# A change to a kernel

A Trainium2 kernel in raw Bass. Each change is traced through the code before it is run; then its result is given, and at the end why.

## The inputs

From the reference program:

~~~python
D_MODEL = 1024
BATCH = 1
SEQ = 256
DEPTH = 2
N_META = 16
N_A_LAYERS = DEPTH // 2
N_B_LAYERS = DEPTH - N_A_LAYERS
N_HEADS = 8
HEAD_DIM = D_MODEL // N_HEADS
N_KV_HEADS = 2
GROUP = N_HEADS // N_KV_HEADS
ROPE_THETA = 500000.0
IDX_HEADS = 4
IDX_DIM = 64
INDEX_TOPK = 256
Q_BLOCK = 128
PEER_HEADS = 8
PEER_QUERY_DIM = 256
PEER_HALF = PEER_QUERY_DIM // 2
N_KEYS = 128
N_EXPERTS = N_KEYS * N_KEYS
PEER_TOPK = 16
PEER_CHUNK = 128
RMS_EPS = 1e-6
A_Q = N_HEADS * HEAD_DIM
A_K = N_KV_HEADS * HEAD_DIM
A_V = N_KV_HEADS * HEAD_DIM
A_QI = IDX_HEADS * IDX_DIM
A_KI = IDX_DIM
A_WI = IDX_HEADS
A_COLS = A_Q + A_K + A_V + A_QI + A_KI + A_WI
A_SPLITS = [A_Q, A_Q + A_K, A_Q + A_K + A_V, A_Q + A_K + A_V + A_QI, A_Q + A_K + A_V + A_QI + A_KI]
kernel_name = "yoco_dsa_stickbreak_peer_meta"
_drawn_inputs = setup_inputs
def setup_inputs(seed: int = 0) -> dict:
    key = jax.random.key(seed)
    ks = jax.random.split(key, 20)
    f32 = jnp.float32
    hd = N_HEADS * HEAD_DIM
    def nrm(k, shape, scale):
        return jax.random.normal(k, shape, f32) * scale
    def gain(k, shape):
        return 1.0 + 0.02 * jax.random.normal(k, shape, f32)
    return {
        "x": nrm(ks[0], (BATCH, SEQ, D_MODEL), 1.0),
        "meta_tokens": nrm(ks[1], (N_META, D_MODEL), 1.0),
        "a_norm": gain(ks[2], (N_A_LAYERS, D_MODEL)),
        "a_w_in": nrm(ks[3], (N_A_LAYERS, D_MODEL, A_COLS), D_MODEL ** -0.5),
        "a_q_norm": gain(ks[4], (N_A_LAYERS, HEAD_DIM)),
        "a_k_norm": gain(ks[5], (N_A_LAYERS, HEAD_DIM)),
        "a_w_o": nrm(ks[6], (N_A_LAYERS, hd, D_MODEL), hd ** -0.5),
        "kv_norm": gain(ks[7], (D_MODEL,)),
        "kv_w": nrm(ks[8], (D_MODEL, 2 * N_KV_HEADS * HEAD_DIM), D_MODEL ** -0.5),
        "b_norm": gain(ks[9], (N_B_LAYERS, D_MODEL)),
        "b_w_q": nrm(ks[10], (N_B_LAYERS, D_MODEL, hd), D_MODEL ** -0.5),
        "b_w_o": nrm(ks[11], (N_B_LAYERS, hd, D_MODEL), hd ** -0.5),
        "ffn_norm": gain(ks[12], (DEPTH, D_MODEL)),
        "peer_w_q": nrm(ks[13], (DEPTH, D_MODEL, PEER_HEADS * PEER_QUERY_DIM), D_MODEL ** -0.5),
        "peer_subkeys": nrm(ks[14], (DEPTH, 2, N_KEYS, PEER_HALF), PEER_HALF ** -0.5),
        "peer_u": nrm(ks[15], (DEPTH, N_EXPERTS, D_MODEL), D_MODEL ** -0.5),
        "peer_v": nrm(ks[16], (DEPTH, N_EXPERTS, D_MODEL), 0.1),
    }
def setup_inputs(seed=0):
    import zlib
    import numpy as np
    out = dict(_drawn_inputs(seed))
    spreads = {}
    factors = {'a_q_norm': 8.0, 'a_k_norm': 8.0, 'kv_norm': 4.544, 'b_norm': 8.0, 'ffn_norm': 5.525}
    for name, (base, spread) in spreads.items():
        noise = np.random.default_rng([zlib.crc32(name.encode()), seed]).standard_normal(out[name].shape)
        drawn = base * np.exp(spread * noise) if base else spread * noise
        out[name] = __import__('jax').numpy.asarray(drawn.astype(out[name].dtype))
    for name, factor in factors.items():
        out[name] = (out[name] * factor).astype(out[name].dtype)
    return out
~~~

## The kernel

This version passes the check below. Parts that the changes do not touch are left out, as marked.

~~~python
from contextlib import ExitStack
import concourse.bass as bass
from concourse import mybir
F32 = mybir.dt.float32
U32 = mybir.dt.uint32
ALU = mybir.AluOpType
ACT = mybir.ActivationFunctionType
AX = mybir.AxisListType
P = 128
D = 1024
KC = D // P
META = 16
TILES = 3
NT = [META, P, P]
OFF = [0, META, META + P]
T = META + 2 * P
KEYS = [META, META + P, T]
HEADS = 8
KV = 2
GROUP = HEADS // KV
IDX_HEADS = 4
TOPK = 64
Q_COLS = HEADS * 128
# ... lines 24 to 26 left out
SEL = 16
# ... lines 28 to 30 left out
EPS = 1e-6
NEG = -1.0e30
MASKED = -3.0e38
TAKEN = -3.4e38
TAKEN_BELOW = -3.2e38
WB = 6
RING = 8
LAG = 13
TAIL = (9, 11, 13, 15)
XC = META + P
class Chain:
    def __init__(self, eng, sem):
        self.eng, self.sem, self.n = eng, sem, 0
# ... lines 44 to 48 left out
    def do(self, ins):
        self.mark(ins)
        self.need()
def build(nc, x, meta, a_norm, a_w_in, a_q_norm, a_k_norm, a_w_o, kv_norm, kv_w, b_norm, b_w_q, b_w_o,
# ... lines 53 to 55 left out
    with ExitStack() as ctx:
        def sb(name, cols, dt=F32, rows=P):
            return ctx.enter_context(nc.sbuf_tensor(name, [rows, cols], dt))
        def sem(name):
            return ctx.enter_context(nc.semaphore(name))
        bank = ctx.enter_context(nc.psum_tensor("banks", [P, 8, 512], F32))
        arena = sb("arena", 16 * D)
        ring = arena[:, :].rearrange("p (k d) -> p k d", d=D)
        w_r = arena[:, 0:KC * (A_COLS - Q_COLS)].rearrange("p (c n) -> p c n", n=A_COLS - Q_COLS)
# ... lines 65 to 70 stand in the diff
        xT = x1_t[:, :].rearrange("p (c n) -> p c n", n=XC)
# ... lines 72 to 74 left out
        QT = qt_t[:, :].rearrange("p (s m n) -> p s m n", s=2, n=XC)
        qm_t = sb("meta_queries_T", 2 * P)
        QM = qm_t[:, :].rearrange("p (c m) -> p c m", c=2)
        s_t = sb("scores", 9 * 2 * P)
        S0 = s_t[:, :].rearrange("p (h k) -> p h k", k=2 * P)
        xr_t = sb("x_rows", TILES * D)
        XR = xr_t[:, :].rearrange("p (i d) -> p i d", d=D)
        dg_t = sb("diagonals", 16 * P)
        DG = dg_t[:, :].rearrange("p (k m) -> p k m", m=P)
# ... lines 84 to 88 left out
        SC, WK = e_t[:, 0:T], e_t[:, T:2 * T]
        R4 = r_t.rearrange("p (h k) -> p h k", k=T)
# ... lines 91 to 97 left out
        oT = [a[:, :].rearrange("p (h n) -> p h n", h=HEADS) for a in o_t]
# ... lines 99 to 107 stand in the diff
        V = V_t[:, :].rearrange("p (i d) -> p i d", d=256)
# ... lines 109 to 114 left out
        WI = WI_t[:, :].rearrange("p (i h) -> p i h", i=TILES)
        BIAS = sb("bias", T)
        BIAS0 = sb("bias_T0", META)
        LATER = sb("later", T + 1)
# ... lines 119 to 126 left out
        skT = skT_t[:, :].rearrange("p (m k) -> p m k", k=P)
        ident = sb("ident", P)
        ones = sb("ones", 1)
        iota16 = sb("iota16", SEL)
        XS = sb("select_tokens", P)
        XSEL = sb("tokens_of_rows", META)
# ... lines 133 to 139 left out
        pick = sb("pick", SEL, U32)
# ... lines 141 to 146 left out
        GE = sb("gate_exp", SEL)
        GS = sb("gate_sum", 2)
        GA = [sb(f"gates{p}", SEL) for p in range(4)]
        DOT = [sb(f"dots{p}", SEL) for p in range(2)]
# ... lines 151 to 154 left out
        RT = sb("roots", 11)
# ... lines 156 to 161 stand in the diff
        s_small = sem("s_small")
        s_rope = sem("s_rope")
# ... lines 164 to 169 stand in the diff
        s_constp = sem("s_constp")
# ... lines 171 to 175 left out
        s_rstd = sem("s_rstd")
        s_xh = sem("s_xh")
        s_xhT = sem("s_xhT")
        s_xT = sem("s_xT")
        s_proj = sem("s_proj")
        s_pj = sem("s_pj")
        s_pjd = sem("s_pjd")
        s_hms = sem("s_hms")
        s_hroot = sem("s_hroot")
        s_roped = sem("s_roped")
        s_qkT = sem("s_qkT")
        s_qk = sem("s_qk")
        s_ix = sem("s_ix")
        s_qkd = sem("s_qkd")
        s_idx = sem("s_idx")
        s_relu = sem("s_relu")
# ... lines 192 to 200 left out
        s_PTd = sem("s_PTd")
        s_pv = sem("s_pv")
        s_oT = sem("s_oT")
        s_wo = sem("s_wo")
        s_res = sem("s_res")
# ... lines 206 to 209 left out
        s_S = sem("s_S")
# ... lines 211 to 222 left out
        NORM = {("a", 1): 0, ("a", 0): 1, ("a", 2): 2, ("f0", 1): 3, ("f0", 0): 4, ("f0", 2): 5,
                ("b", 0): 6, ("b", 1): 7, ("f1", 1): 8, ("b", 2): 9, ("f1", 2): 10}
        XTC = [2, 4, 6, 8, 10, 12, 14, 18, 20, 24, 26]
        GAIN = {"a": 0, "kv": 1, "b": 2, "f0": 3, "f1": 4}
        PARTS = {p: n + 1 for n, p in enumerate(((1, "x"), (0, "x"), (0, "k"), (1, "k"), (1, "qa"), (1, "qb"),
                                                 (2, "x"), (2, "k"), (2, "q"), (0, "q")))}
        EVICTED = {p: n + 1 for n, p in enumerate(((1, "x"), (0, "x"), (1, "qa"), (1, "qb"), (2, "x"), (2, "q"), (0, "q")))}
# ... lines 230 to 233 left out
        WITH_Q = {(1, "qa"): 1, (1, "qb"): 2, (2, "q"): 3, (0, "q"): 4}
        KEPT = {"x": 1, "k": 2, (2, "x"): 3, (2, "k"): 4}
        ATT = {(0, 1): 0, (0, 0): 1, (0, 2): 2, (1, 1): 3, (1, 2): 4}
        STEPS = {(0, 1): 0, (0, 2): 24, (1, 1): 48, (1, 2): 84}
# ... lines 238 to 242 left out
        EVENTS = {}
# ... lines 244 to 247 left out
        SCORES = {}
        for _l, _i, _n in ((0, 1, 4), (0, 2, 4), (0, 0, 1), (1, 1, 4), (1, 2, 4)):
# ... lines 250 to 256 stand in the diff
            return 2 - 2 * g + j if (l, i) == (0, 1) else (0, 4, 5)[j]
# ... lines 258 to 264 left out
        def weights_at(l, i, g):
            return XH[:, :].rearrange("p (j m) -> p j m", m=512) if (l, i, g) == (0, 1, 1) else PT
# ... lines 267 to 271 left out
        def first_block(l, i, kind):
            at = {"wo": 0, "pq": 8} if l == 0 else {"kv": 0, "bq": 4, "wo": 12, "pq": 20}
            return STEPS[l, i] + at[kind]
        GROUPS = ([(0, 1, j) for j in range(8)] + [(0, 0, 0)] + [(0, 2, j) for j in range(8)] +
                  [(1, 1, j) for j in range(8)] + [(1, 2, j) for j in range(8)])
        NG = len(GROUPS)
        ROUTE_STEPS = 9
# ... lines 279 to 285 stand in the diff
            return [(k, name, l, i, g) for k, name in zip(slots, ("logits", "soft_a", "soft_b", "turn", "turned", "pv"))] + \
                ([(slots[2] + 1, "soft_c", l, i, g), (slots[2] + 2, "soft_d", l, i, g)] if l else [])
        def norm_work(k, kind, i):
            return [(k, "norm", kind, i), (k + 1, "xhT", kind, i), (k + 2, "xT", kind, i)]
        def blocks_work(name, what, blocks, slots):
# ... lines 291 to 309 stand in the diff
                    blocks_work("kv", (i,), range(0, 4), (24, 26, 28, 30)) +
# ... lines 311 to 327 left out
        def _(sp):
# ... lines 329 to 351 left out
            for b, (kind, m) in enumerate(STREAM):
                if b >= WB:
                    sp.wait_ge(s_wbu, b - WB + 1)
                if b == STEPS[1, 1]:
# ... lines 356 to 362 stand in the diff
            sp.wait_ge(s_out, 32)
        @block.gpsimd
        def _(pool):
# ... lines 366 to 390 left out
            def u_rows_of(n, k):
                if k == 0:
                    pool.wait_ge(s_ids, n + 1)
                    if n == 0:
                        pool.wait_ge(s_proj, PARTS[2, "k"])
                if 16 * n + k >= RING:
# ... lines 397 to 404 stand in the diff
            for s in range(16 * NG + LAG):
# ... lines 406 to 410 left out
        def _(act):
            c = Chain(act, s_actc)
            A = act.activation
            def norm(kind, i):
# ... lines 415 to 428 left out
                act.wait_ge(s_rstd, k + 1)
                A(XH[:n, :], hx[:n, i, :], ACT.Copy, scale=RS[:n, k:k + 1]).then_inc(s_xh, 1)
            def project(i, part):
# ... lines 432 to 438 stand in the diff
                    for h in range(4):
# ... lines 440 to 445 left out
                ins.then_inc(s_pj, 1)
# ... lines 447 to 453 stand in the diff
                if part in ("qa", "qb"):
                    src = bank[:, 4 if part == "qa" else 5, :].rearrange("p (h n) -> p h n", n=n)
# ... lines 456 to 459 left out
            def select(i):
                n, keys = NT[i], KEYS[i]
                act.wait_ge(s_idx, i)
                if i == 1:
                    src = bank[:n, 0:2, :].rearrange("p b (t k) -> p t b k", k=256)[:, :, :, :keys]
                    A(R4[:n, :, :keys].rearrange("p (t b) k -> p t b k", b=2), src, ACT.Relu, scale=IDX_SCALE).then_inc(s_relu, 1)
                else:
                    A(R4[:n, 0:3, :keys], bank[:n, 0:3, :keys], ACT.Relu, scale=IDX_SCALE)
                    A(R4[:n, 3, :keys], bank[:n, 6, :keys], ACT.Relu, scale=IDX_SCALE).then_inc(s_relu, 1)
            def soft(l, i, g):
                n, keys, t = NT[i], KEYS[i], ATT[l, i]
                u = 2 * t + g
                act.wait_ge(s_e1, u + 1)
                if l == 0:
                    z = logits_at(l, i, g)[:n, :, :keys]
                    A(z, z, ACT.Exp).then_inc(s_e2, 1)
                else:
                    c.do(A(E4[:n, :, :keys], E4[:n, :, :keys], ACT.Exp, scale=-1.0))
                    A(E4[:n, :, :keys], E4[:n, :, :keys], ACT.Ln, bias=1.0).then_inc(s_e2, 1)
            def soft_d(l, i, g):
                n, keys, u = NT[i], KEYS[i], 2 * ATT[l, i] + g
                act.wait_ge(s_e3, u - 6 + 1)
                A(L[:n, :, :keys], L[:n, :, :keys], ACT.Exp).then_inc(s_probb, 1)
            def turned(l, i, g):
# ... lines 484 to 489 stand in the diff
                A(oT[i][:, GROUP * g:GROUP * (g + 1), :],
                  bank[:, pv_bank(l, i, g), :GROUP * n].rearrange("p (h n) -> p h n", n=n), ACT.Copy).then_inc(s_oT, 1)
            def pq(l, i, m):
                if m % 4 < 3:
                    return
                q, e, se = m // 4, EVENTS[l, i, "pq", m // 4], SCORES[l, i, m // 4]
                w = XC if (l, i) == (0, 2) else P
                b = 2 + 2 * (e % 2)
# ... lines 498 to 503 stand in the diff
                A(QT[:, q % 2, :, 0:w].rearrange("p (b m) n -> p b m n", b=2), src, ACT.Copy).then_inc(s_ev, 1)
            def scores(l, i, q):
                se = SCORES[l, i, q]
                act.wait_ge(s_s, se + 1)
                if i == 0:
                    A(S0[:, 8, :], bank[:, 0, 0:2 * P], ACT.Copy).then_inc(s_S, 1)
                    return
# ... lines 511 to 517 stand in the diff
                e = EVENTS[1, i, "kv", 0]
                act.wait_ge(s_wbu, first_block(1, i, "kv") + 4)
# ... lines 520 to 524 left out
            def bq(i, m):
                if m % 4 < 3:
                    return
                e = EVENTS[1, i, "bq", m // 4]
# ... lines 529 to 535 stand in the diff
            project(1, "x")
# ... lines 537 to 542 left out
            qk(1, "qa")
# ... lines 544 to 559 stand in the diff
            def gelu(n, half):
                a = slice(8 * half, 8 * half + 8)
                act.wait_ge(s_dots, 16 * n + 8 * half + 8)
# ... lines 563 to 565 left out
            def diagonals(n, half):
                act.wait_ge(s_act, 2 * n + half + 1)
                w, own = (P, ident) if GROUPS[n][1] else (META, XSEL)
                for k in range(8 * half, 8 * half + 8):
# ... lines 570 to 582 stand in the diff
# ... lines 583 to 597 left out
        def _(dve):
# ... lines 599 to 654 left out
            def project(i):
                n, b = NT[i], PBANK[i, "k"]
                dve.wait_ge(s_proj, PARTS[i, "k"])
                dve.tensor_copy(PJ[i, "k"][:n, 8:10, :], bank[:n, b, 0:256].rearrange("p (b d) -> p b d", d=P))
                dve.tensor_copy(V[:n, i, :], bank[:n, b, 256:512]).then_inc(s_pjd, 1)
            def index(i):
                n, pj, a = NT[i], PJ[i, "x"], 0 if i else 4
                dve.wait_ge(s_pj, EVICTED[i, "x"])
# ... lines 663 to 669 stand in the diff
                if part == "k":
                    dve.wait_ge(s_pjd, COPIED[i])
# ... lines 672 to 693 stand in the diff
                dve.tensor_copy(qiT[i][:, :, :], bank[:, b, 0:256].rearrange("p (h n) -> p h n", n=P))
                if i == 1:
                    dve.tensor_copy(kiT[:, 0:META], bank[:, b, 384:400])
# ... lines 697 to 722 stand in the diff
                    dve.wait_ge(s_PTp, u + 1)
                    for j in range(i):
                        kn = NT[j]
                        ins = dve.tensor_copy(weights_at(l, i, g)[:kn, j, :GROUP * n], bank[:kn, turn_bank(l, i, g, j), :GROUP * n])
                    ins.then_inc(s_PTd, 1)
# ... lines 728 to 771 left out
            def res(l, i, m):
# ... lines 773 to 775 left out
# ... lines 776 to 782 stand in the diff
                norm("a", i)
# ... lines 784 to 796 left out
            k_out(1)
# ... lines 798 to 825 stand in the diff
                elif p == 1:
# ... lines 827 to 879 left out
            def fin(n):
                l, i = ENDS[n]
                dve.wait_ge(s_vused, 16 * n + 16 - (len(TAIL) if n == NG - 1 else 0))
# ... lines 883 to 888 stand in the diff
                    slot = k % RING
                    dve.wait_ge(s_ld[slot], 16 * (2 * n + k // RING + 1))
# ... lines 891 to 911 left out
        def _(pe):
            mm = pe.matmul
            def put(dst, src):
                return pe.transpose(dst, src, ident[:src.shape[0], :src.shape[0]])
# ... lines 916 to 918 left out
            for m in range(4):
                ins = put(bank[:, 1, P * m:P * m + P], sk_rows[:, m, :])
# ... lines 921 to 933 stand in the diff
                src, o = (xT, META) if i == 1 else (xT2, META if i else 0)
                if chunks[0] == 0:
# ... lines 936 to 938 left out
                    elif part in ("qa", "qb"):
                        pe.wait_ge(s_relu, 1)
# ... lines 941 to 950 stand in the diff
                    if cc % 4 == 0 and (i, part) in ((1, "x"), (0, "k"), (1, "qa"), (1, "qb")):
                        pe.wait_ge(s_win[2 * ("x", "k", "qa", "qb").index(part) + cc // 4], 16)
                    cols = [(0, 512), (512, 1024)] if part == "q" else [(1792, 1856)] if (i, part) == (0, "x") else [PCOLS[part]]
# ... lines 954 to 959 stand in the diff
                pe.wait_ge(s_ix, INDEXED[0 if i == 1 else 2])
                b = 2 if i == 1 else 6
                if i == 2:
                    pe.wait_ge(s_pjd, COPIED[0])
                for m in range(3):
                    ins = put(bank[:, b, P * m:P * m + P], PJ[i, "x"][:, 12 + m, :])
                if i == 1:
                    ins = put(bank[:, b, 384:400], PJ[0, "x"][:META, 14, :])
# ... lines 968 to 975 stand in the diff
                        a = 256 + META * m
                        ins = put(bank[:, b, a:a + META], PJ[0, "k"][:META, 8 + m, :])
                ins.then_inc(s_qkT, 1)
# ... lines 979 to 986 stand in the diff
                for h in range(h0, h1):
# ... lines 988 to 995 stand in the diff
                for h in range(IDX_HEADS):
                    r = slice(64 * (h % 2), 64 * (h % 2) + 64)
                    dst = bank[:n, h % 2, 256 * (h // 2):256 * (h // 2) + keys] if i == 1 else bank[:n, (0, 1, 2, 6)[h], :keys]
                    ins = mm(dst, qiT[i][r, h // 2, :], kiT[r, :keys], start=True, stop=True)
                ins.then_inc(s_idx, 1)
            def logits(l, i, g):
                n, keys = NT[i], KEYS[i]
                if (l, i) == (0, 1):
                    pe.wait_ge(s_qk, WITH_Q[1, "qb" if g else "qa"])
                    if g == 0:
                        pe.wait_ge(s_pjd, COPIED[1])
# ... lines 1007 to 1012 stand in the diff
                for h in range(GROUP):
                    ins = mm(logit_banks(l, i, g)[:, h, :], qT[i][:, GROUP * g + h, :], kT[:, g, :keys], start=True, stop=True)
                ins.then_inc(s_logit, 1)
            def turn(l, i, g):
                n, u = NT[i], 2 * ATT[l, i] + g
                if l == 0:
                    pe.wait_ge(s_prob, u + 1)
                else:
                    pe.wait_ge(s_probb, u - 6 + 1)
                for j in range(i + 1):
                    for h in range(GROUP):
                        ins = put(bank[:, turn_bank(l, i, g, j), h * n:h * n + n],
                                  logits_at(l, i, g)[:n, h, OFF[j]:OFF[j] + P])
                ins.then_inc(s_PTp, 1)
            def pv(l, i, g):
                n, u = NT[i], 2 * ATT[l, i] + g
                pe.wait_ge(s_PT, u + 1)
                if i:
                    pe.wait_ge(s_PTd, PTD[l, i] + g + 1)
                for j in range(i + 1):
                    kn = NT[j]
# ... lines 1034 to 1040 stand in the diff
            def two_banks(e):
                if e >= 2:
                    pe.wait_ge(s_ev, e - 1)
                return 2 + 2 * (e % 2)
# ... lines 1045 to 1050 stand in the diff
                    pe.wait_ge(s_res, WO_CHUNK[l, i] + 1)
# ... lines 1052 to 1061 left out
            def pq(l, i, m):
                o, w = (0, META + P) if (l, i) == (0, 2) else (META, P)
# ... lines 1064 to 1071 stand in the diff
                        a = w * (q % 2)
                        ins = mm(bank[:, to + q // 2, a:a + w], ws[:, k, P * q:P * q + P], xT[:, cc, o:o + w],
                                 start=cc == 0 and q % 2 == 0, stop=cc == KC - 1, skip_group_check=True)
                ins.then_inc(s_wbu, 1)
            def scores(l, i, q):
# ... lines 1077 to 1087 stand in the diff
                    ins = mm(bank[:, m, :], XS[:META, :], XH[:META, 512 * m:512 * m + 512], start=True, stop=True)
                ins.then_inc(s_xr0, 1)
            def kv(i, m):
# ... lines 1091 to 1132 left out
            project(1, "qb", range(4, 8))
# ... lines 1134 to 1164 stand in the diff
                w, slot = (P if i else META), RING + k % RING
# ... lines 1166 to 1188 left out
    cols = []
# ... lines 1190 to 1193 left out
    return np.ascontiguousarray(np.concatenate(cols, axis=1).astype(np.float32))
# ... lines 1195 to 1209 left out
~~~

## The check

Each version is built for the chip and then run in the instruction-level simulator with its race detector on. The run must end, and the outputs must be finite and agree with the reference within bounds. A version can fail by a data race, a semaphore race, a deadlock, NaN or inf, wrong values, a read of memory that it has not written, or a refusal by the build. The simulator fills memory that was never written with NaN and refuses most reads of bytes that still belong to an earlier tile. The race detector takes semaphore waits and drains, with what follows from them, as order. Queue order serves between TensorE's matmuls and transposes, except in the row-tile case below; on another engine it does not order a compute instruction's write after an earlier compute instruction's read, whatever the distance. It also counts as data races, when nothing orders them, two engines on one PSUM bank and 32-partition quadrant, reads included; two matmuls from different row tiles of one tiling mode into one bank and quadrant; and two Pool instructions in which different Q7 cores both read or both write the same 16 partitions, the cores being counted from each operand's start partition. A wait on an engine's compute instruction covers its earlier compute instructions. Most reads of SBUF or PSUM bytes last written under another tensor's name are refused, padding included.

## Change 1, to the kernel above

~~~diff
--- before.py
+++ after.py
@@ -65,6 +65,7 @@
         w_q = arena[:, 8 * D:8 * D + KC * Q_COLS].rearrange("p (c n) -> p c n", n=Q_COLS)
         wb_t = sb("weight_blocks", WB * D)
         wb = wb_t[:, :].rearrange("p (s c n) -> p s c n", s=WB, n=512)
+        wb1 = wb_t[:, :].rearrange("p (s c n) -> p s c n", s=WB, n=256)
         hx_t = sb("residual", TILES * D)
         hx = hx_t[:, :].rearrange("p (i d) -> p i d", d=D)
         x1_t = sb("x_norm_T", KC * XC)
@@ -99,9 +100,9 @@
         oT = [oT[0], oT[1], oT[1]]
         PJ = {1: s_t[:, 0:1920], 0: xr_t[:, 0:1920], 2: re_t[:, 256:2176]}
         PJ = {(i, part): a for i, a in PJ.items() for part in ("x", "k", "qa", "qb")}
-        PJ[0, "q"], PJ[2, "q"] = xr_t[:, 0:Q_COLS], xr_t[:, 2 * D:2 * D + Q_COLS]
+        PJ[0, "q"], PJ[2, "q"], PJ[2, "k"] = xr_t[:, 0:Q_COLS], xr_t[:, 2 * D:2 * D + Q_COLS], s_t[:, D:D + 1280]
         PJ = {k: a.rearrange("p (b d) -> p b d", d=P) for k, a in PJ.items()}
-        JUNK, TMPX = DG[:, 0:8, :], dg_t[:, D:D + 160]
+        JUNK, JUNKQ, TMPX = DG[:, 0:8, :], DG[:, 8:16, :], dg_t[:, D:D + 160]
         XH = sb("x_norm", D)
         grow = sb("ffn_gain_row", D)
         V_t = sb("values", TILES * 256)
@@ -156,6 +157,7 @@
         RS = sb("rstd", 11)
         nt_ = sb("newton", 1)
         hs = sb("head_sums", 40)
+        hs0 = sb("head_sums0", 40)
         red = sb("reductions", 24)
         m8 = sb("max8", 8)
         s_x = [sem(f"s_x{i}") for i in range(TILES)]
@@ -164,6 +166,10 @@
         s_win = [sem(f"s_win{c}") for c in range(8)]
         s_wb = [sem(f"s_wb{k}") for k in range(WB)]
         s_wbu = sem("s_wbu")
+        s_wqu = sem("s_wqu")
+        s_h0 = sem("s_h0")
+        s_h0s = sem("s_h0s")
+        s_h0S = sem("s_h0S")
         s_ev = sem("s_ev")
         s_grow = sem("s_grow")
         s_const = sem("s_const")
@@ -250,7 +256,7 @@
             for _q in range(_n):
                 SCORES[_l, _i, _q] = len(SCORES)
         WO_CHUNK = {(0, 1): 0, (0, 2): 2, (1, 1): 4, (1, 2): 6}
-        PBANK = {(1, "x"): 3, (0, "x"): 7, (0, "k"): 6, (1, "k"): 2, (1, "qa"): 0, (1, "qb"): 1, (2, "x"): 7, (2, "k"): 6,
+        PBANK = {(1, "x"): 3, (0, "x"): 7, (0, "k"): 6, (1, "k"): 2, (1, "qa"): 0, (1, "qb"): 1, (2, "x"): 7, (2, "k"): 7,
                  (2, "q"): 6, (0, "q"): 6}
         PCOLS = {"x": (1536, A_COLS), "k": (1024, 1536), "qa": (0, 512), "qb": (512, 1024)}
         def turn_bank(l, i, g, j):
@@ -279,7 +285,7 @@
         ROUTE_AT = {}
         for _m in range(1, NG):
             for _p in range(ROUTE_STEPS):
-                _at = max(16 * (_m - 1) - 3, 0) + _p
+                _at = (15 if _m == 2 else max(16 * (_m - 1) - 3, 0)) + _p
                 ROUTE_AT.setdefault(divmod(_at, 16), []).append((_m, _p))
         ENDS = {7: (0, 1), 8: (0, 0), 16: (0, 2), 24: (1, 1), 32: (1, 2)}
         def half_work(l, i, g, slots):
@@ -291,19 +297,22 @@
             return [(k, name, *what, m) for m, k in zip(blocks, slots, strict=True)]
         def attention_a():
             wo, pq = ("wo", (0, 2)), ("pq", (0, 2))
-            return (blocks_work("pq", (0, 1), range(8, 16), (9, 10, 11, 12, 13, 14, 15, 16)) +
-                    [(12, "scores", 0, 1, 2), (16, "scores", 0, 1, 3)] +
-                    [(17, "qk", 2, "q"), (18, "qkT", 2, "q"), (19, "qk_out", 2, "q"),
-                     (20, "qk", 0, "q"), (21, "qkT", 0, "q"), (22, "qk_out", 0, "q")] +
+            return ([(2, "pj", 2, "q"), (9, "pj", 0, "q")] +
+                    [(k, "pick", 2, range(r, r + 1)) for k, r in zip((9, 10, 11, 12), range(4, 8))] +
+                    blocks_work("pq", (0, 1), range(4, 8), (10, 11, 12, 13)) + [(14, "scores", 0, 1, 1)] +
+                    [(15, "qk_a", 2, "q"), (15, "qk", 2, "q"), (17, "qk_b", 2, "q"), (18, "qkT", 2, "q"), (18, "qk_out", 2, "q"),
+                     (17, "qk_a", 0, "q"), (17, "qk", 0, "q"), (19, "qk_b", 0, "q"), (20, "qkT", 0, "q"), (20, "qk_out", 0, "q")] +
+                    blocks_work("pq", (0, 1), range(8, 12), (15, 17, 19, 21)) + [(23, "scores", 0, 1, 2)] +
                     half_work(0, 0, 0, (24, 24, 24, 25, 25, 26)) + half_work(0, 0, 1, (27, 27, 27, 28, 28, 29)) +
                     half_work(0, 2, 0, (31, 31, 33, 35, 37, 38)) + half_work(0, 2, 1, (40, 40, 42, 44, 46, 47)) +
-                    blocks_work(*wo, range(0, 4), (48, 51, 53, 56)) + [(58, "res", 0, 2, 0)] +
-                    blocks_work(*wo, range(4, 8), (59, 61, 64, 67)) + [(69, "res", 0, 2, 1)] +
-                    norm_work(70, "f0", 0) + [(71, "xrow0"), (72, "xrow", 0, 0)] +
-                    norm_work(72, "f0", 2) + [(74, "xrow", 0, 2)] +
-                    blocks_work(*pq, range(16), (75, 77, 79, 81, 83, 84, 86, 88, 90, 92, 94, 96, 98, 100, 102, 104)) +
-                    [(84, "scores", 0, 2, 0), (91, "scores", 0, 2, 1), (98, "scores", 0, 2, 2), (106, "scores", 0, 2, 3),
-                     (106, "scores", 0, 0, 0)])
+                    blocks_work("pq", (0, 1), range(12, 16), (48, 49, 50, 51)) + [(53, "scores", 0, 1, 3)] +
+                    blocks_work(*wo, range(0, 4), (54, 57, 59, 62)) + [(64, "res", 0, 2, 0)] +
+                    blocks_work(*wo, range(4, 8), (65, 67, 70, 73)) + [(75, "res", 0, 2, 1)] +
+                    norm_work(76, "f0", 0) + [(77, "xrow0"), (78, "xrow", 0, 0)] +
+                    norm_work(78, "f0", 2) + [(80, "xrow", 0, 2)] +
+                    blocks_work(*pq, range(16), (81, 83, 85, 87, 89, 90, 92, 94, 96, 98, 100, 102, 104, 106, 108, 110)) +
+                    [(90, "scores", 0, 2, 0), (97, "scores", 0, 2, 1), (104, "scores", 0, 2, 2), (112, "scores", 0, 2, 3),
+                     (112, "scores", 0, 0, 0)])
         def attention_b(i):
             wo, pq = ("wo", (1, i)), ("pq", (1, i))
             return ((norm_work(18, "b", 0) if i == 1 else []) + norm_work(20 if i == 1 else 19, "b", i) +
@@ -356,7 +365,11 @@
                     sp.wait_ge(s_xr, 3)
                     sp.dma_start(grow[:, :], ffn_norm[1:2].broadcast_to([P, D])).then_inc(s_grow, 16)
                 at, cols = 2 * (m % 4), 512 * (m // 4)
-                sp.dma_start(wb[:, b % WB, :, :], rows[kind][:, at:at + 2, cols:cols + 512]).then_inc(s_wb[b % WB], 16)
+                if STEPS[0, 1] + 8 <= b < STEPS[0, 1] + 12:
+                    at, cols = 4 * (m % 2), 256 * (m // 2)
+                    sp.dma_start(wb1[:, b % WB, :, :], rows[kind][:, at:at + 4, cols:cols + 256]).then_inc(s_wb[b % WB], 16)
+                else:
+                    sp.dma_start(wb[:, b % WB, :, :], rows[kind][:, at:at + 2, cols:cols + 512]).then_inc(s_wb[b % WB], 16)
             for i in (1, 2):
                 sp.wait_ge(s_fin, FIN[1, i])
                 sp.dma_start(out[0, (i - 1) * P:i * P, :], hx[:, i, :]).then_inc(s_out, 16)
@@ -397,8 +410,11 @@
                     pool.wait_ge(s_dots, 16 * n + k + 1 - RING)
                 gather(u_rows, IDS[n % 4], k, k % RING)
             def v_rows_of(n, k):
-                if n == 0 and k == 0:
-                    pool.wait_ge(s_proj, PARTS[0, "q"])
+                if n == 0 and k < RING:
+                    if k < RING - 1:
+                        pool.wait_ge(s_wqu, k + 1)
+                    else:
+                        pool.wait_ge(s_proj, PARTS[0, "q"])
                 if 16 * n + k >= RING:
                     pool.wait_ge(s_vused, 16 * n + k + 1 - RING)
                 gather(v_rows, IDS[n % 4], k, RING + k % RING)
@@ -432,7 +448,14 @@
                 n, b, pj = NT[i], PBANK[i, part], PJ[i, part]
                 act.wait_ge(s_proj, PARTS[i, part])
                 if part == "q":
-                    ins = A(pj[:n, 0:8, :], bank[:n, b:b + 2, :].rearrange("p b (h d) -> p (b h) d", d=P), ACT.Copy)
+                    src, own = bank[:n, b:b + 2, :].rearrange("p b (h d) -> p (b h) d", d=P), hs if i else hs0
+                    A(pj[:n, 0:8, :], src, ACT.Copy)
+                    for h in range(8):
+                        ins = A(JUNKQ[:n, h, :], src[:, h, :], ACT.Square, accum_out=own[:n, h:h + 1])
+                elif part == "k":
+                    A(pj[:n, 8:10, :], bank[:n, b, 0:256].rearrange("p (h d) -> p h d", d=P), ACT.Copy)
+                    A(V[:n, i, :], bank[:n, b, 256:512], ACT.Copy).then_inc(s_pjd, 1)
+                    return
                 elif part != "x":
                     h0 = HEAD_RANGE[part][0]
                     A(pj[:n, h0:h0 + 4, :], bank[:n, b, :].rearrange("p (h d) -> p h d", d=P), ACT.Copy)
@@ -447,7 +470,8 @@
             def qk(i, part):
                 n, h0, h1 = NT[i], *HEAD_RANGE[part]
                 act.wait_ge(s_hms, NORMED[i, part])
-                A(hs[:n, 20 + h0:20 + h1], hs[:n, h0:h1], ACT.Sqrt).then_inc(s_hroot, 1)
+                own = hs0 if (i, part) == (0, "q") else hs
+                A(own[:n, 20 + h0:20 + h1], own[:n, h0:h1], ACT.Sqrt).then_inc(s_hroot, 1)
             def qk_out(i, part):
                 n, (h0, h1) = NT[i], HEAD_RANGE[part]
                 act.wait_ge(s_qkT, TURNED[i, part])
@@ -484,6 +508,8 @@
                 n, u = NT[i], 2 * ATT[l, i] + g
                 act.wait_ge(s_PTp, u + 1)
                 A(weights_at(l, i, g)[:n, i, :GROUP * n], bank[:n, turn_bank(l, i, g, i), :GROUP * n], ACT.Copy).then_inc(s_PT, 1)
+                if (l, i, g) == (0, 1, 0):
+                    A(weights_at(l, i, g)[:META, 0, :GROUP * n], bank[:META, turn_bank(l, i, g, 0), :GROUP * n], ACT.Copy).then_inc(s_PTd, 1)
             def pv(l, i, g):
                 n, u = NT[i], 2 * ATT[l, i] + g
                 act.wait_ge(s_pv, u + 1)
@@ -498,6 +524,9 @@
                 act.wait_ge(s_wbu, first_block(l, i, "pq") + m + 1)
                 if se:
                     act.wait_ge(s_s, se - 1)
+                if (l, i, q) == (0, 1, 0):
+                    A(QT[:, 0, 2:4, 0:P], bank[:, b + 1, 0:2 * P].rearrange("p (m n) -> p m n", n=P), ACT.Copy).then_inc(s_ev, 1)
+                    return
                 src = bank[:, b:b + 2, 0:2 * w].rearrange("p b (m n) -> p b m n", n=w)
                 if w == XC:
                     A(QM[:, :, :].rearrange("p c (h t) -> p h c t", t=META)[:, 2 * q:2 * q + 2], src[:, :, :, 0:META], ACT.Copy)
@@ -511,7 +540,19 @@
                 if (l, i) != (0, 1):
                     prev = {(0, 2): 0, (1, 1): 9, (1, 2): 17}[l, i]
                     act.wait_ge(s_ids, prev + 2 * q + 2)
+                if (l, i) == (0, 1):
+                    act.wait_ge(s_rstd, NORM["f0", 1] + 1)
+                    h, root = 1 if q == 0 else 0, RS[:, NORM["f0", 1]:NORM["f0", 1] + 1]
+                    A(S0[:, 2 * q + h:2 * q + 2, :], bank[:, q % 2, 2 * P * h:].rearrange("p (h k) -> p h k", k=2 * P), ACT.Copy,
+                      scale=root).then_inc(s_S, 1)
+                    return
                 A(S0[:, 2 * q:2 * q + 2, :], bank[:, q % 2, :].rearrange("p (h k) -> p h k", h=2), ACT.Copy).then_inc(s_S, 1)
+            def first_head():
+                act.wait_ge(s_wbu, first_block(0, 1, "pq") + 2)
+                A(QT[:, 0, 0:2, 0:P], bank[:, 2, 0:2 * P].rearrange("p (m n) -> p m n", n=P), ACT.Copy).then_inc(s_h0, 1)
+                act.wait_ge(s_h0s, 1)
+                act.wait_ge(s_rstd, NORM["f0", 1] + 1)
+                A(S0[:, 0, :], bank[:, 1, 0:2 * P], ACT.Copy, scale=RS[:, NORM["f0", 1]:NORM["f0", 1] + 1]).then_inc(s_h0S, 1)
             def kv(i, m):
                 if m < 3:
                     return
@@ -529,7 +570,7 @@
                 act.wait_ge(s_wbu, first_block(1, i, "bq") + m + 1)
                 A(qT[i][:, m - 3:m + 1, :], bank[:, 2 + 2 * (e % 2), :].rearrange("p (h n) -> p h n", n=P), ACT.Copy).then_inc(s_ev, 1)
             gap = {"norm": norm, "qk": qk, "qk_out": qk_out, "soft_a": soft, "soft_d": soft_d, "turned": turned,
-                   "pv": pv, "pq": pq, "scores": scores, "kv": kv, "bq": bq}
+                   "pv": pv, "pq": pq, "scores": scores, "kv": kv, "bq": bq, "pj": project}
             act.wait_ge(s_const, 2)
             norm("a", 1)
             norm("a", 0)
@@ -544,16 +585,17 @@
             project(1, "qb")
             qk_out(1, "qa")
             qk(1, "qb")
+            A(GE[:, 0:1], ones[:, 0:1], ACT.Exp)
+            project(2, "x")
             qk_out(1, "qb")
-            for g in range(2):
-                soft(0, 1, g)
-            project(2, "x")
-            for g in range(2):
-                turned(0, 1, g)
-                pv(0, 1, g)
+            soft(0, 1, 0)
+            turned(0, 1, 0)
+            soft(0, 1, 1)
+            pv(0, 1, 0)
+            turned(0, 1, 1)
+            pv(0, 1, 1)
             select(2)
             norm("f0", 1)
-            qk(2, "k")
             def gate_exp(m):
                 act.wait_ge(s_best, m + 1)
                 A(GE[:, :], best[:, :], ACT.Exp, bias=nb0[:, :], accum_out=GS[:, 0:1]).then_inc(s_gexp, 1)
@@ -570,13 +612,12 @@
                     if n and k % 4 == 0:
                         act.wait_ge(s_vused, 16 * (n - 1) + k + 4)
                     A(DG[:, k, :w], own[:, :], ACT.Copy, scale=AV[n % 2][:, k:k + 1]).then_inc(s_DG, 1)
-            for q in range(2):
-                pq(0, 1, 4 * q + 3)
-                scores(0, 1, q)
-                if q == 0:
-                    gate_exp(0)
-            project(2, "q")
-            project(0, "q")
+            first_head()
+            pq(0, 1, 3)
+            project(2, "k")
+            scores(0, 1, 0)
+            gate_exp(0)
+            qk(2, "k")
             for n in range(NG + 1):
                 if n:
                     gelu(n - 1, 1)
@@ -663,7 +704,7 @@
                 heads = pj[:n, 12:15, :].rearrange("p b (t d) -> p (b t) d", d=64)
                 c.do(rotate(heads[:, a:5, :], i, 8, 32, 5 - a, TMPX))
                 dve.tensor_copy(pj[:n, 14, 64:128], pj[:n, 14, 0:64]).then_inc(s_ix, 1)
-            def qk(i, part):
+            def qk(i, part, half=0):
                 n, p, pj = NT[i], NORMED[i, part], PJ[i, part]
                 h0, h1 = HEAD_RANGE[part]
                 heads = h1 - h0
@@ -672,22 +713,31 @@
                 else:
                     dve.wait_ge(s_pj, EVICTED[i, part])
                 qk = pj[:n, h0:h1, :]
-                ms, rs, rt, tmp = (hs[:n, 10 * m + h0:10 * m + h1] for m in range(4))
+                own = hs0 if (i, part) == (0, "q") else hs
+                ms, rs, rt, tmp = (own[:n, 10 * m + h0:10 * m + h1] for m in range(4))
+                if half == 1:
+                    ts(ms, ms, 1.0 / P, EPS, ALU.mult, ALU.add).then_inc(s_hms, 1)
+                    return
                 if p > 1:
                     dve.wait_ge(s_roped, p - 1)
                 if (i, part) == (2, "k"):
                     dve.wait_ge(s_pv, 2)
-                if part in ("q", "k"):
+                if part == "k":
                     sq = TMP[:n, :heads * P].rearrange("p (h d) -> p h d", d=P)
                     c.do(tt(sq, qk, qk, ALU.mult))
                     c.do(dve.reduce_sum(ms, sq, AX.X))
-                ts(ms, ms, 1.0 / P, EPS, ALU.mult, ALU.add).then_inc(s_hms, 1)
+                if half == 0:
+                    ts(ms, ms, 1.0 / P, EPS, ALU.mult, ALU.add).then_inc(s_hms, 1)
                 dve.wait_ge(s_hroot, p)
                 c.do(inverse_root(rs, ms, rt, tmp))
                 c.do(tt(qk, qk, rs.unsqueeze(2).broadcast_to([n, heads, P]), ALU.mult))
                 gain = kg if part == "k" else qg
                 c.do(tt(qk, qk, gain[:n, :].unsqueeze(1).broadcast_to([n, heads, P]), ALU.mult))
                 rotate(qk, i, 16, 0, heads).then_inc(s_roped, 1)
+            def qk_a(i, part):
+                qk(i, part, 1)
+            def qk_b(i, part):
+                qk(i, part, 2)
             def index_out(i):
                 dve.wait_ge(s_qkT, TURNED["x" if i == 1 else (2, "x")])
                 b = 2 if i == 1 else 6
@@ -697,26 +747,28 @@
                 dve.tensor_copy(kiT[:, OFF[i]:OFF[i] + P], bank[:, b, 256:384]).then_inc(s_qkd, 1)
             def k_out(i):
                 dve.wait_ge(s_qkT, TURNED["k" if i == 1 else (2, "k")])
-                b = 3 if i == 1 else 7
+                b = 3 if i == 1 else 0
                 if i == 1:
                     dve.tensor_copy(kT[:, :, 0:META], bank[:, b, 256:288].rearrange("p (h n) -> p h n", n=META))
                 dve.tensor_copy(kT[:, :, OFF[i]:OFF[i] + P], bank[:, b, 0:256].rearrange("p (h n) -> p h n", n=P)).then_inc(s_qkd, 1)
             def later(i, strict):
                 a = P + META - OFF[i] + strict
                 return LATER[:NT[i], a:a + KEYS[i]]
-            def select(i):
+            def select(i, rounds=range(TOPK // 8)):
                 n, keys = NT[i], KEYS[i]
-                dve.wait_ge(s_relu, i)
-                c.do(ts(SC[:n, :keys], R4[:n, 0, :keys], WI[:n, i, 0:1], None, ALU.mult))
-                for h in range(1, IDX_HEADS):
-                    c.do(stt(SC[:n, :keys], R4[:n, h, :keys], WI[:n, i, h:h + 1], SC[:n, :keys], ALU.mult, ALU.add))
-                c.do(tt(SC[:n, :keys], SC[:n, :keys], later(i, 0), ALU.min))
-                for r in range(TOPK // 8):
+                if rounds[0] == 0:
+                    dve.wait_ge(s_relu, i)
+                    c.do(ts(SC[:n, :keys], R4[:n, 0, :keys], WI[:n, i, 0:1], None, ALU.mult))
+                    for h in range(1, IDX_HEADS):
+                        c.do(stt(SC[:n, :keys], R4[:n, h, :keys], WI[:n, i, h:h + 1], SC[:n, :keys], ALU.mult, ALU.add))
+                    c.do(tt(SC[:n, :keys], SC[:n, :keys], later(i, 0), ALU.min))
+                for r in rounds:
                     src, dst = (SC, WK) if r % 2 == 0 else (WK, SC)
                     c.do(dve.max(m8[:n, :], src[:n, :keys]))
                     c.do(dve.match_replace(dst[:n, :keys], m8[:n, :], src[:n, :keys], TAKEN))
-                c.do(ts(BIAS[:n, :keys], dst[:n, :keys], TAKEN_BELOW, NEG, ALU.is_gt, ALU.mult))
-                c.do(tt(BIAS[:n, :keys], BIAS[:n, :keys], later(i, 0), ALU.min))
+                if rounds[-1] == TOPK // 8 - 1:
+                    c.do(ts(BIAS[:n, :keys], SC[:n, :keys], TAKEN_BELOW, NEG, ALU.is_gt, ALU.mult))
+                    c.do(tt(BIAS[:n, :keys], BIAS[:n, :keys], later(i, 0), ALU.min))
             def turned(l, i, g):
                 n, u = NT[i], 2 * ATT[l, i] + g
                 if i:
@@ -776,7 +828,7 @@
                 if (l, i) == (0, 2):
                     tt(hx[:META, 0, d], hx[:META, 0, d], bank[:META, 4, :], ALU.add)
                 tt(hx[:, i, d], hx[:, i, d], bank[:, 3 + 2 * m, :], ALU.add).then_inc(s_res, 1)
-            gap = {"norm": norm, "xT": xt, "qk": qk, "soft_a": soft_a, "soft_b": soft_b, "soft_c": soft_c, "soft_d": soft_d,
+            gap = {"norm": norm, "xT": xt, "qk_a": qk_a, "qk_b": qk_b, "pick": select, "soft_a": soft_a, "soft_b": soft_b, "soft_c": soft_c, "soft_d": soft_d,
                    "turned": turned, "res": res,
                    "xrow": xrow}
             for i in (1, 0):
@@ -798,28 +850,26 @@
             qk(1, "qb")
             for g in range(2):
                 soft_a(0, 1, g)
-            for g in range(2):
                 soft_b(0, 1, g)
-            turned(0, 1, 0)
             index(2)
             turned(0, 1, 1)
             index_out(2)
-            select(2)
+            select(2, range(0, 4))
             res(0, 1, 0)
             res(0, 1, 1)
+            xt("f0", 1)
             norm("f0", 1)
-            xt("f0", 1)
-            project(2)
-            qk(2, "k")
             xrow(0, 1)
-            k_out(2)
             def route(m, p):
                 l, i, j = GROUPS[m]
                 s0 = S0[:, j if i else 8, :]
                 if p:
                     c.need()
                 if p == 0:
-                    dve.wait_ge(s_S, SCORES[l, i, j // 2] + 1)
+                    if m:
+                        dve.wait_ge(s_S, SCORES[l, i, j // 2] + 1)
+                    else:
+                        dve.wait_ge(s_h0S, 1)
                     for h in range(2):
                         ins = dve.max(top[:, 16 * h:16 * h + 8], s0[:, P * h:P * h + P])
                     c.mark(ins)
@@ -883,6 +933,8 @@
                 tt(hx[:NT[i], i, :], hx[:NT[i], i, :], bank[:NT[i], 6:8, :].rearrange("p b n -> p (b n)"), ALU.add).then_inc(s_fin, 1)
             for p in range(ROUTE_STEPS):
                 route(0, p)
+            qk(2, "k")
+            k_out(2)
             for n in range(NG):
                 x_row = XR[:, GROUPS[n][1], :]
                 for k in range(16):
@@ -921,13 +973,19 @@
             ins.then_inc(s_tr, 1)
             def xht(kind, i):
                 k, n = NORM[kind, i], NT[i]
-                pe.wait_ge(s_xh, k + 1)
+                src = XH[:n, :]
+                if (kind, i) == ("f0", 1):
+                    src = hx[:n, i, :]
+                else:
+                    pe.wait_ge(s_xh, k + 1)
                 for hf in range(2):
+                    if (kind, i) == ("f0", 1):
+                        pe.wait_ge(s_res, hf + 1)
                     if k:
                         pe.wait_ge(s_xT, XTC[k - 1])
                     for m in range(4):
                         cc = 4 * hf + m
-                        ins = put(bank[:, 4 + hf, m * n:m * n + n], XH[:n, P * cc:P * cc + P])
+                        ins = put(bank[:, 4 + hf, m * n:m * n + n], src[:, P * cc:P * cc + P])
                     ins.then_inc(s_xhT, 1)
             def project(i, part, chunks=range(KC)):
                 n, b = NT[i], PBANK[i, part]
@@ -941,10 +999,10 @@
                     elif (i, part) == (2, "x"):
                         pe.wait_ge(s_pj, EVICTED[0, "x"])
                     elif (i, part) == (2, "k"):
+                        pe.wait_ge(s_pj, EVICTED[2, "x"])
+                    elif (i, part) == (2, "q"):
                         pe.wait_ge(s_relu, 2)
-                    elif (i, part) == (2, "q"):
                         pe.wait_ge(s_pjd, COPIED[2])
-                        pe.wait_ge(s_qkd, KEPT[2, "k"])
                     elif (i, part) == (0, "q"):
                         pe.wait_ge(s_pj, EVICTED[2, "q"])
                 for cc in chunks:
@@ -954,6 +1012,8 @@
                     for m, (a, z) in enumerate(cols):
                         w = w_q[:, cc, a:z] if a < Q_COLS else w_r[:, cc, a - Q_COLS:z - Q_COLS]
                         ins = mm(bank[:n, b + m, :z - a], src[:, cc, o:o + n], w, start=cc == 0, stop=cc == KC - 1)
+                    if (i, part) == (0, "q") and cc < KC - 1:
+                        ins.then_inc(s_wqu, 1)
                 if chunks[-1] == KC - 1:
                     ins.then_inc(s_proj, 1)
             def index_t(i):
@@ -968,8 +1028,10 @@
                 ins.then_inc(s_qkT, 1)
             def k_t(i):
                 pe.wait_ge(s_roped, NORMED[i, "k"])
-                b = 3 if i == 1 else 7
+                b = 3 if i == 1 else 0
                 pe.wait_ge(s_pj, EVICTED[i, "x"])
+                if i == 2:
+                    pe.wait_ge(s_S, 1)
                 for m in range(2):
                     ins = put(bank[:, b, P * m:P * m + P], PJ[i, "k"][:, 8 + m, :])
                     if i == 1:
@@ -979,8 +1041,11 @@
             def qk_t(i, part):
                 n, pj, (h0, h1) = NT[i], PJ[i, part], HEAD_RANGE[part]
                 pe.wait_ge(s_roped, NORMED[i, part])
-                if part == "q":
-                    pe.wait_ge(s_S, 4)
+                if (i, part) == (2, "q"):
+                    pe.wait_ge(s_S, 2)
+                    pe.wait_ge(s_qkd, KEPT[2, "k"])
+                elif part == "q":
+                    pe.wait_ge(s_qk, WITH_Q[2, "q"])
                 else:
                     pe.wait_ge(s_xT, XTC[NORM["a", 2]])
                 b = {"q": 0, "qa": 4, "qb": 5}[part]
@@ -988,8 +1053,6 @@
                     a = (h - h0) * n
                     ins = put(bank[:, b + a // 512, a % 512:a % 512 + n], pj[:n, h, :])
                 ins.then_inc(s_qkT, 1)
-                if part == "q":
-                    pe.wait_ge(s_qk, WITH_Q[i, part])
             def select(i):
                 n, keys = NT[i], KEYS[i]
                 pe.wait_ge(s_qkd, KEPT["x" if i == 1 else (2, "x")])
@@ -1007,6 +1070,8 @@
                         pe.wait_ge(s_qkd, KEPT["k"])
                     else:
                         pe.wait_ge(s_pj, EVICTED[1, "qb"])
+                elif l == 0 and g == 0:
+                    pe.wait_ge(s_S, 3)
                 if l == 1 and g == 0:
                     pe.wait_ge(s_ev, EVENTS[1, i, "bq", 1] + 1)
                     pe.wait_ge(s_S, SCORES[(0, 0, 0) if i == 1 else (1, 1, 3)] + 1)
@@ -1034,7 +1099,8 @@
                     ins = mm(bank[:, pv_bank(l, i, g), :GROUP * n], V[:kn, j, P * g:P * g + P], weights_at(l, i, g)[:kn, j, :GROUP * n],
                              start=j == 0, stop=j == i)
                 ins.then_inc(s_pv, 1)
-                pe.wait_ge(s_oT, u + 1)
+                if (l, i) != (0, 1):
+                    pe.wait_ge(s_oT, u + 1)
             def weights(b):
                 pe.wait_ge(s_wb[b % WB], 16 * (b // WB + 1))
                 return wb[:, b % WB, :, :]
@@ -1045,6 +1111,8 @@
             def wo(l, i, m):
                 b = first_block(l, i, "wo") + m
                 if (l, i) == (0, 1):
+                    if m % 4 == 0:
+                        pe.wait_ge(s_oT, m // 4 + 1)
                     m = WO_FIRST[m]
                 hf = m // 4
                 if (l, i) == (0, 2) and m == 4:
@@ -1064,8 +1132,17 @@
                 b, e = first_block(l, i, "pq") + m, EVENTS[l, i, "pq", m // 4]
                 if m == 0:
                     pe.wait_ge(s_xT, XTC[NORM[("f0", "f1")[l], i]])
+                    pe.wait_ge(s_relu, 2)
                 to = two_banks(e) if m % 4 == 0 else 2 + 2 * (e % 2)
                 ws = weights(b)
+                if (l, i) == (0, 1) and m < 4:
+                    for k in range(4):
+                        cc = 4 * (m % 2) + k
+                        for q in range(2):
+                            ins = mm(bank[:, to + m // 2, P * q:P * q + P], wb1[:, b % WB, k, P * q:P * q + P], xT[:, cc, o:o + w],
+                                     start=cc == 0 and q == 0, stop=cc == KC - 1, skip_group_check=True)
+                    ins.then_inc(s_wbu, 1)
+                    return
                 for k in range(2):
                     cc = 2 * (m % 4) + k
                     for q in range(4):
@@ -1077,11 +1154,18 @@
                 se = SCORES[l, i, q]
                 if se:
                     pe.wait_ge(s_S, se)
+                if se == 2:
+                    pe.wait_ge(s_qk, WITH_Q[0, "q"])
                 pe.wait_ge(s_ev, EVENTS[l, i or 2, "pq", q if i else 3] + 1)
-                for k in range(4 if i else 2):
+                for k in range(2 if se == 0 else 0, 4 if i else 2):
                     qs = QM[:, k, :] if i == 0 else QT[:, q % 2, k, :][:, META:XC] if (l, i) == (0, 2) else QT[:, q % 2, k, 0:P]
                     ins = mm(bank[:, q % 2, P * k:P * k + P], qs, skT[:, 2 * l + k % 2, :], start=True, stop=True)
                 ins.then_inc(s_s, 1)
+            def first_scores():
+                pe.wait_ge(s_h0, 1)
+                for k in range(2):
+                    ins = mm(bank[:, 1, P * k:P * k + P], QT[:, 0, k, 0:P], skT[:, k, :], start=True, stop=True)
+                ins.then_inc(s_h0s, 1)
             def xrow0():
                 pe.wait_ge(s_xh, NORM["f0", 0] + 1)
                 for m in range(2):
@@ -1134,31 +1218,34 @@
             qk_t(1, "qa")
             project(2, "x", range(0, 3))
             logits(0, 1, 0)
-            project(2, "x", range(3, 6))
+            project(2, "x", range(3, 8))
             qk_t(1, "qb")
             logits(0, 1, 1)
-            project(2, "x", range(6, 8))
+            project(2, "k", range(0, 2))
             turn(0, 1, 0)
+            project(2, "k", range(2, 4))
             pv(0, 1, 0)
-            for m in range(2):
+            project(2, "k", range(4, 5))
+            wo(0, 1, 0)
+            turn(0, 1, 1)
+            wo(0, 1, 1)
+            pv(0, 1, 1)
+            index_t(2)
+            wo(0, 1, 2)
+            wo(0, 1, 3)
+            select(2)
+            for m in range(4, 8):
                 wo(0, 1, m)
-            index_t(2)
-            turn(0, 1, 1)
-            pv(0, 1, 1)
-            wo(0, 1, 2)
-            select(2)
-            for m in range(3, 8):
-                wo(0, 1, m)
-            project(2, "k")
             xht("f0", 1)
-            for m in range(4):
+            project(2, "k", range(5, 6))
+            for m in range(3):
                 pq(0, 1, m)
+            first_scores()
+            pq(0, 1, 3)
+            project(2, "k", range(6, 8))
+            scores(0, 1, 0)
+            project(2, "q")
             k_t(2)
-            scores(0, 1, 0)
-            for m in range(4, 8):
-                pq(0, 1, m)
-            scores(0, 1, 1)
-            project(2, "q")
             project(0, "q")
             def v_sum(n, k):
                 l, i, j = GROUPS[n]
~~~

### Trace

1. Hunks in order.
- `wb1` is a second view of `wb_t`, 4 chunks by 256 columns.
- `PJ[2,"k"]` moves to `s_t[:, 1024:2304]`. JUNKQ is `DG[:, 8:16]`.
- `hs0` and semaphores s_wqu, s_h0, s_h0s, s_h0S are new.
- PBANK[2,"k"] goes from 6 to 7.
- ROUTE_AT: group 2 starts at step 15.
- `attention_a` has new slots; the final scores move from 106 to 112.
- SP loads blocks 8 to 11 in the new shape. Pool gathers v rows per `s_wqu`.
- ACT: q squares, the k eviction, a wider `turned`, `first_head`, scaled score copies, a new order.
- DVE: split `qk`, split `select`, `xt` before `norm`, later `qk(2,"k")`.
- PE: `xht` from hx, split project(2,"k"), k_t in bank 0, removed s_oT waits, `first_scores`, a new order.

2. Weight blocks 8 to 11. For m=0..3, SP uses at=0,4,0,4 and cols=0,0,256,256. PE uses `cc = 4 * (m % 2) + k` and bank `to + m // 2`, so m=0,1 finish bank 2 and m=2,3 finish bank 3. `start=cc == 0 and q == 0` clears each bank once, and q=1 then overwrites on clear bits. The first head's ACT copy waits for `first_block(0, 1, "pq") + 2` = 10, while m=2 writes another bank. The shapes and the order agree.

3. Does skipping normalisation change the values? `xht` transposes hx after `pe.wait_ge(s_res, hf + 1)`. The projection and the scores are linear, and each score row is a token, so `scale=root` on the copy supplies rstd. Both copies wait for `NORM["f0", 1] + 1` = 4. First-head scores sit in bank 1, columns 0 to 255; the other head is in bank 0 from 256. They go to S0 rows 0 and 1. The values agree.

4. Does a v gather overwrite weights in use? Slot 8+k is arena columns (8+k)*1024, which is chunk k of w_q. PE increments s_wqu after the second matmul of chunk k, for chunks 0 to 6; slot 15 waits for the whole projection. project(2,"q") is earlier on PE. Every gathered slot follows its last reader.

5. s_PTd now has ACT's increment for g=0 and DVE's for g=1. DVE first waits for s_PTp 2, from turn(0,1,1), which PE issues after pv(0,1,0) has waited for s_PTd 1. The increments cannot swap. The dropped s_oT waits reappear in `wo` at m=0 and m=4. The pv bank and WO_FIRST are left out, so what m=2,3 may touch before s_oT reaches 2 cannot be read here.

6. Buffers. PJ[2,"k"] blocks 8 and 9 land at s_t columns 2048 to 2303, which is S0 row 8, unused until scores(0,0,0). JUNKQ covers TMPX, but index(2) is ordered before project(2,"q") through s_ix and s_proj. hs0 keeps tile 0's statistics apart from hs. The `pick` rounds 4 to 7 alternate SC and WK, and round 7 ends in SC, which BIAS reads.

7. Banks 0 and 1. k_t(2) waits for s_S 1; qk_t(2,"q") for s_S 2 and k_out; qk_t(0,"q") for qk_out(2); scores se=2 for s_qk 4; logits(0,0) for s_S 3. project(2,"q") in banks 6 and 7 waits for s_relu 2 and s_pjd. Each new writer has its reader's wait.

8. Does xrow(0,1) still follow XH? Earlier, `xt` implied s_xh through PE's wait; now it does not. The body of `xrow` is left out, so this stays an unproved worry.

9. Start-up cycle? DVE route 0 waits for s_h0S, given by first_head on ACT; ACT's project(2,"k") waits for PE's chunks 6 and 7, issued after pq 3. gate_exp(0) then meets route 0, and qk(2,"k") follows on both. project(0,"q") waits for the eviction ACT does in slot 2, which needs no v rows. No cycle here.

10. Does every route find its scores? ROUTE_AT gives `max(16 * (_m - 1) - 3, 0)`.
- m=1 at 0 needs s_S 1: done before the loop.
- m=2 at 15 needs scores in slot 14. On DVE, ACT at 14 depends only on work ahead of step 15, so this resolves.
- m=4 at 45 needs slot 23; m=6 at 77 needs slot 53.
- m=8 is GROUPS[8] = (0,0,0). Its first step is 16*7-3 = 109, that is n=6, k=13.

SCORES numbers (0,1) 0 to 3, (0,2) 4 to 7 and (0,0,0) 8. So `dve.wait_ge(s_S, SCORES[l, i, j // 2] + 1)` waits for 9 at step 109. The ninth increment comes from `A(S0[:, 8, :], bank[:, 0, 0:2 * P], ACT.Copy).then_inc(s_S, 1)`, and its slot is now `(112, "scores", 0, 0, 0)`. Before the change it was 106, three steps ahead of the route.

11. Can ACT reach slot 112 while DVE stands at 109? 112 is n=7, k=0. ACT's loop opens with `if n:` and `gelu(n - 1, 1)`, here gelu(6,1), whose wait is `act.wait_ge(s_dots, 16 * n + 8 * half + 8)` = 96+8+8 = 112. Dots 111 and 112 are n=6, k=14 and 15 on DVE, behind the blocked route at k=13. At most 110 dots exist. ACT therefore waits for DVE, and DVE for ACT's slot 112. The eighth score, also moved to 112, is on the same far side, so s_S cannot even pass 7. The engines' queues are in order, so neither can step around its wait. The exact placement of the slot calls in ACT's loop is left out; with slot numbers read as 16n+k, as ROUTE_AT's divmod does, they follow gelu(6,1).

12. Weighing. Banks, semaphores and values in the printed early part hold. The unseen xrow wait and pv bank are possible races only. The cycle between route(8,0) at 109 and scores(0,0,0) at 112 arises on every schedule: the score work moved six steps and the route stayed. The forecast is a hang near the end of group 6.

Verdict before the run: it deadlocks (chance of passing: 13 in 100).

### Result

The version deadlocked.

~~~text
DeadlockException: Deadlock detected!
simulate(): machine quiescent with 7 timeline(s) still parked — deadlock:
  Core 0: ACT waits for DVE, DVE waits for ACT.
  Core 0: ACT is stuck at I-5019 (EventSemaphore, just before kernel.py:607): s_dots (Sem186) is 110 and must be >= 112. DVE I-7248 (TensorScalarPtr, kernel.py:945) would add 1, but comes 3 instructions after I-7244, where DVE is stuck; 417 more instructions would add to it.
  Core 0: DVE is stuck at I-7244 (Max, kernel.py:874): s_S (Sem182) is 7 and must be >= 9. ACT I-5023 (Activation, kernel.py:549) would add 1, but comes 3 instructions after I-5019, where ACT is stuck; 9 more instructions would add to it.
  Core 0: SP is stuck at I-179 (DMACopy, kernel.py:372): s_wbu (Sem119) is 48 and must be >= 49. PE I-11541 (Matmult, kernel.py:1189) would add 1, but comes 198 instructions after I-11279, where PE is stuck; 71 more instructions would add to it.
  Core 0: PL is stuck at I-1268 (RegisterMove, just before kernel.py:401): s_dots (Sem186) is 110 and must be >= 111. DVE I-7248 (TensorScalarPtr, kernel.py:945) would add 1, but comes 3 instructions after I-7244, where DVE is stuck; 417 more instructions would add to it.
  Core 0: PE is stuck at I-11279 (EventSemaphore, just before kernel.py:1162): s_S (Sem182) is 7 and must be >= 8. ACT I-5023 (Activation, kernel.py:549) would add 1, but comes 3 instructions after I-5019, where ACT is stuck; 9 more instructions would add to it.
~~~

## Trying a fix

Steps 10 and 11 found it: DVE holds `s_dots` at 110 in route(8,0) at step 109, while ACT needs 112 before slot 112 can lift `s_S` from 7 to 9. The route must start once dot 111 is behind it; moving it keeps the score slots.

~~~diff
--- before.py
+++ after.py
@@ -286,5 +286,5 @@
         for _m in range(1, NG):
             for _p in range(ROUTE_STEPS):
-                _at = (15 if _m == 2 else max(16 * (_m - 1) - 3, 0)) + _p
+                _at = {2: 15, 8: 112}.get(_m, max(16 * (_m - 1) - 3, 0)) + _p
                 ROUTE_AT.setdefault(divmod(_at, 16), []).append((_m, _p))
         ENDS = {7: (0, 1), 8: (0, 0), 16: (0, 2), 24: (1, 1), 32: (1, 2)}
~~~

DVE now issues dots 110 and 111 before route(8,0), so gelu(6,1) passes and ACT reaches both score copies. The route fills steps 112 to 120, before group 9's at 125 and group 8's first gather at 128. The left-out place of gate_exp(8) could still close a cycle, though group 1 already uses the same relative steps. The unseen end of the run and the xrow wait of step 8 carry most of the risk. Chance of passing: 66 in 100.

The patched version passed the check.

The run confirms that a route begun at step 112 ends the cycle; the patched version was not run on a chip. It cures the fault with no added wait, and the score slots stay. It gives up three steps of lead between group 8's route and its first dot at step 128. The try numbers dots by step from 0, so its dots 110 and 111 are the ones that step 11 of the trace counts as 111 and 112. Score slots moved ahead of step 109 would break the same cycle only if the `pq` blocks that they need, the last of them in slot 110, moved ahead of them too. The place of `gate_exp(8)`, which the try left open, raised nothing.

## Why change 1 failed

The deciding rule is the code's semaphore arithmetic over queues kept in order: a wait must not stand ahead of work on its own engine that the awaited producer needs first. Before the change, slot 106 had both score copies in ACT's queue three steps ahead of the route, behind gelu waits that DVE could already meet. The Trainium skill's PSUM page has the ScalarE and VectorE queues as strict FIFO, so a chip would hang too (not run).

The trace in hindsight. The forecast was right, and steps 10 and 11 decided it; both hold. The message names no slots; 109 and 112 come from the code.

Step 11 rested on the left-out placement of ACT's slot calls. The message bears that reading out, and the patched version passes with only the route's start moved. Steps 5 and 8 left open the pv bank, WO_FIRST and whether `xrow(0,1)` waits for XH. The patched version keeps those lines and the check raised nothing there, which settles the doubts for the checker only. No second fault was asserted.

To carry over. When work is moved between slots of engines that run in lockstep by counters, recompute for each consumer its own fixed slot and test that the producer's new slot comes earlier, or that the two can meet at one slot. Test also that the producer's engine does not first wait there for later work of the consumer.
